# A change to a kernel

A Trainium2 kernel in Tile. Each change is traced through the code before it is run; then its result is given, and at the end why.

## The inputs

From the reference program:

~~~python
D_MODEL = 2048
BATCH = 1
SEQ = 512
DEPTH = 1
CHUNK = 64
Q_BLOCK = 128
EPS = 1e-6
CONV_WIDTH = 1024
CONV_K = 3
MLA_HEADS = 16
Q_LORA = 512
KV_LORA = 512
QK_NOPE = 128
QK_ROPE = 64
V_HEAD = 128
MLA_WIDTH = MLA_HEADS * V_HEAD
ROPE_THETA = 10000.0
MEM_TOKENS = 256
MEM_HEADS = 4
MEM_HEAD_DIM = 256
MEM_WIDTH = MEM_HEADS * MEM_HEAD_DIM
IN_SPLITS = (
    CONV_WIDTH, CONV_WIDTH, CONV_WIDTH, CONV_WIDTH,
    Q_LORA, KV_LORA, QK_ROPE, MLA_WIDTH,
    MEM_WIDTH, MEM_WIDTH,
    D_MODEL, D_MODEL, D_MODEL,
)
IN_WIDTH = sum(IN_SPLITS)
kernel_name = "hybrid_conv_mla_memory_block"
_drawn_inputs = setup_inputs
def setup_inputs(seed: int = 0) -> dict:
    key = jax.random.key(seed)
    ks = jax.random.split(key, 24)
    f32 = jnp.float32
    def w(k, shape, fan_in):
        return jax.random.normal(k, shape, f32) * (fan_in ** -0.5)
    def gain(k, shape):
        return 1.0 + 0.02 * jax.random.normal(k, shape, f32)
    x = jax.random.normal(ks[0], (BATCH, SEQ, D_MODEL), f32)
    offsets = jax.random.randint(ks[1], (BATCH, 1), 0, 64, dtype=jnp.int32) * CHUNK
    positions = (offsets + jnp.arange(SEQ, dtype=jnp.int32)[None, :]).astype(jnp.int32)
    mem = jax.random.normal(ks[2], (BATCH, MEM_TOKENS, D_MODEL), f32)
    L = DEPTH
    return {
        "x": x,
        "positions": positions,
        "mem": mem,
        "norm_g": gain(ks[3], (L, D_MODEL)),
        "w_in": w(ks[4], (L, D_MODEL, IN_WIDTH), D_MODEL),
        "conv_w": w(ks[5], (L, CONV_K, CONV_WIDTH), CONV_K),
        "w_conv_out": w(ks[6], (L, CONV_WIDTH, D_MODEL), CONV_WIDTH),
        "mla_q_norm_g": gain(ks[7], (L, Q_LORA)),
        "w_uq": w(ks[8], (L, Q_LORA, MLA_HEADS * (QK_NOPE + QK_ROPE)), Q_LORA),
        "mla_kv_norm_g": gain(ks[9], (L, KV_LORA)),
        "w_ukv": w(ks[10], (L, KV_LORA, MLA_HEADS * (QK_NOPE + V_HEAD)), KV_LORA),
        "mla_qn_nope_g": gain(ks[11], (L, QK_NOPE)),
        "mla_qn_rope_g": gain(ks[12], (L, QK_ROPE)),
        "mla_kn_nope_g": gain(ks[13], (L, QK_NOPE)),
        "mla_kn_rope_g": gain(ks[14], (L, QK_ROPE)),
        "w_mla_out": w(ks[15], (L, MLA_WIDTH, D_MODEL), MLA_WIDTH),
        "mem_norm_g": gain(ks[16], (L, D_MODEL)),
        "w_mem_kv": w(ks[17], (L, D_MODEL, 2 * MEM_WIDTH), D_MODEL),
        "mem_qn_g": gain(ks[18], (L, MEM_HEAD_DIM)),
        "mem_kn_g": gain(ks[19], (L, MEM_HEAD_DIM)),
        "w_mem_out": w(ks[20], (L, MEM_WIDTH, D_MODEL), MEM_WIDTH),
        "w_o": w(ks[21], (L, D_MODEL, D_MODEL), D_MODEL),
    }
def setup_inputs(seed=0):
    import zlib
    import numpy as np
    out = dict(_drawn_inputs(seed))
    spreads = {}
    factors = {'norm_g': 4.709,
     'mla_q_norm_g': 42.467,
     'mla_kv_norm_g': 50.678,
     'mla_qn_nope_g': 48.624,
     'mla_qn_rope_g': 64.0,
     'mla_kn_nope_g': 49.142,
     'mla_kn_rope_g': 64.0,
     'mem_norm_g': 43.198,
     'mem_qn_g': 44.11,
     'mem_kn_g': 46.175}
    for name, (base, spread) in spreads.items():
        noise = np.random.default_rng([zlib.crc32(name.encode()), seed]).standard_normal(out[name].shape)
        drawn = base * np.exp(spread * noise) if base else spread * noise
        out[name] = __import__('jax').numpy.asarray(drawn.astype(out[name].dtype))
    for name, factor in factors.items():
        out[name] = (out[name] * factor).astype(out[name].dtype)
    return out
~~~

## The kernel

This version passes the check below. Parts that the changes do not touch are left out, as marked.

~~~python
from collections import defaultdict
from contextlib import ExitStack
import numpy as np
import concourse.bacc as bacc
import concourse.bass as bass
import concourse.tile as tile
from concourse import mybir
from concourse.bass_utils import run_bass_kernel_spmd
F32 = mybir.dt.float32
F32R = mybir.dt.float32r
I32 = mybir.dt.int32
AF = mybir.ActivationFunctionType
# ... lines 13 to 28 left out
KC = 2
# ... lines 30 to 66 left out
def body(ctx, tc, a, out):
# ... lines 68 to 84 left out
    def split(src, hi, lo, g=None):
        act.activation(hi, src, AF.Copy, scale=1.0 if g is None else g)
        if g is None:
            vec.tensor_tensor(out=lo, in0=src, in1=r32(hi), op=ALU.subtract)
        else:
            vec.scalar_tensor_tensor(out=lo, in0=src, scalar=g, in1=r32(hi),
                                     op0=ALU.mult, op1=ALU.subtract)
    def load_w(src, n, cut=False):
# ... lines 93 to 95 left out
        for c in range(0, KC * n, step):
            nc.sync.dma_start(raw[:, c:c + step], src[:, c:c + step])
# ... lines 98 to 113 left out
    def dense(src, n, xT, mode, tag, nblk=4):
        banks = [bank(tag) for _ in range(nblk)]
        for _ in dense_steps(banks, src, n, xT, mode):
            pass
        return banks
    def dense_steps(banks, src, n, xT, mode, before=None, nk=None, fine=False, cut=False, ahead=()):
        raws = {}
        nblk, nch = len(banks), (nk or len(xT)) // KC
        for c in range(nch):
            if c in ahead:
                raws.update({i: load_w(src[i], n) for i in ahead if i not in raws})
            if before is not None:
                before(c)
            raw = raws[c] if c in raws else load_w(src[c], n, cut and c == 0)
# ... lines 128 to 149 left out
    def transpose4(src, tag="aux"):
        b = bank(tag)
        for i, s in enumerate(src):
# ... lines 153 to 234 left out
    for grp in range(4):
# ... lines 236 to 352 left out
        res = [block()[1] for _ in range(4)]
# ... lines 354 to 358 left out
    def latent(banks, src, n, mode="T"):
        for _ in dense_steps(banks, src, n, hT, mode):
# ... lines 361 to 402 left out
    def rotate(eng, src, ta, tb, ct, st):
        lo_, hi_ = slice(0, HALF), slice(HALF, 64)
        eng.tensor_tensor(out=ta, in0=src, in1=ct, op=ALU.mult)
        eng.tensor_tensor(out=tb[..., lo_], in0=src[..., hi_], in1=st[..., lo_], op=ALU.mult)
        eng.tensor_tensor(out=tb[..., hi_], in0=src[..., lo_], in1=st[..., hi_], op=ALU.mult)
# ... lines 408 to 487 left out
    first = project(0, res0, "aux")
# ... lines 489 to 506 left out
    def attend(head, h, qrb, kn, vs, qn, qd):
        def feat(src, tag, gcol):
            b = transpose4(src)
# ... lines 510 to 587 left out
    for grp in range(NG):
# ... lines 589 to 612 left out
    class Chunk:
        def __init__(self, us, prep, mm, lead=2, pre=None):
            self.us, self.prep, self.mm, self.pre, self.done = us, prep, mm, pre, []
            self.lead, self.first = lead, 3
            self.index = len(plan)
            plan.append(self)
    plan, at, phases = [], defaultdict(list), defaultdict(list)
    todo, spare, force, patient = [], [], set(), set()
    now, seq = [-3], [0]
    def later(delay, us, fn):
        seq[0] += 1
        todo.append((now[0] + delay, seq[0], us, fn))
    room_of = {"y": 4, "r0": 1, "r1": 1, "m": 8}
    used = defaultdict(int)
    def when(c, tag, fn):
        def hook():
            if used[tag] >= room_of[tag]:
                when(now[0] + 1, tag, fn)
            else:
                used[tag] += 1
                fn()
        at[c].append(hook)
    def in_turn(tag, loads):
        def hook():
            while loads and loads[0][0] <= now[0] and used[tag] < room_of[tag]:
                used[tag] += 1
                loads.pop(0)[1]()
            if loads:
                at[max(loads[0][0], now[0] + 1)].append(hook)
        at[loads[0][0]].append(hook)
# ... lines 643 to 649 left out
    def when_raw(c, n, kind, fn):
        def hook():
            if len(raws_free if kind is None else [k for k in raws_free if k == kind]) < n:
                when_raw(now[0] + 1, n, kind, fn)
            else:
                fn()
        at[c].append(hook)
# ... lines 657 to 659 left out
    def drive():
        n, npre, nprep, room = len(plan), 0, 0, 0.0
        for c in range(-3, n + 6):
            now[0] = c
            for fn in at.pop(c, ()):
# ... lines 665 to 667 left out
            while npre < n and npre - plan[npre].first <= c:
                if plan[npre].pre is not None:
                    plan[npre].pre()
                    room -= 1.22
                npre += 1
            while nprep < n and nprep - plan[nprep].lead <= c:
                plan[nprep].prep()
# ... lines 675 to 678 left out
            while True:
                t = next((t for t in sorted(todo) if t[0] <= c and getattr(t[3], "by", n + 9) <= c), None)
# ... lines 681 to 693 left out
            if 0 <= c < n:
                plan[c].mm()
                for delay, cost, fn in plan[c].done:
                    later(1 + delay, cost, fn)
        assert not todo and not spare and not at and not phases, (todo, spare, at, phases)
# ... lines 699 to 701 left out
    def piece(fn, *tiles, by=None):
# ... lines 703 to 705 left out
        if by is not None:
            run_.by = by
# ... lines 708 to 722 left out
    def plain_group(src, nch, kc, n, xs, early=4, lead=2, tag=None, mode="F", turn=True):
        banks = []
        first = len(plan)
        for c in range(nch):
            hold = {}
            def load(hold=hold, c=c):
                t = take_raw("W")[1].rearrange("p k n -> p (k n)")
                nc.sync.dma_start(t, src[c])
                hold["raw"] = t
            def prep(hold=hold):
# ... lines 733 to 736 left out
            def mm(hold=hold, c=c):
# ... lines 738 to 748 left out
            k = Chunk(5.44, prep, mm, lead)
            when_raw(max(-3, k.index - early), 1, "W", load)
        return first, banks
    PRODUCTS = (("P1", "X", "00"), ("P7", "Y", "T3"), ("P5", "Z", "T1"), ("P6", "W", "T2"),
                ("P2", "X", "10"), ("P4", "Y", "T4"), ("P3", "Z", "11"))
    def pair(t):
        return t.rearrange("p (b t) -> p b t", b=2)
    PLAIN_ORDER = [(n, ch) for n in range(7) for ch in range(2)]
    HALVES_ORDER = [(n, ch) for ch in range(2) for n in range(4)] + PLAIN_ORDER[8:]
    def block_group(src, tokens, consume, loads=(-8, -7, -3, -2), add=None, halves=False):
        first = len(plan)
        w, kinds, bk, sc = {}, {}, {}, {}
        loaded = [0, 2, 4, 1, 3, 5, 6, 7] if halves else list(range(8))
        def load():
            for _ in range(2):
                i = loaded.pop(0)
                kinds[i], t = take_raw()
                w[i] = t.rearrange("p k n -> p (k n)")
                nc.sync.dma_start(w[i], src[i])
        def done_raw(*idx):
            raws_free.extend(kinds[i] for i in idx)
        for d in loads:
            when_raw(max(-3, first + d), 2, None, load)
        def results(name):
# ... lines 773 to 783 left out
                used["r0"] += 1
                sc["r0"] = pres.tile([P, 2, S], F32, tag="r0", name="r0")
                if add is None:
                    act.activation(sc["r0"][:, :, :HS], pair(bk["X"]), AF.Copy)
                else:
                    for nb in range(2):
                        vec.tensor_tensor(out=sc["r0"][:, nb, :HS], in0=bk["X"][:, nb * HS:(nb + 1) * HS],
                                          in1=add[nb][:, :HS], op=ALU.add)
            def c10():
                vec.tensor_tensor(out=sc["r1"][:, :, :HS], in0=pair(bk["Y"]), in1=pair(sc["u"]), op=ALU.add)
            def c01():
                vec.tensor_tensor(out=sc["r0"][:, :, HS:], in0=pair(bk["Z"]), in1=pair(sc["u"]), op=ALU.add)
            def add_u():
                for nb in range(2):
                    cols = slice(nb * HS, (nb + 1) * HS)
                    vec.tensor_tensor(out=sc["u"][:, cols], in0=sc["u"][:, cols], in1=add[nb][:, HS:], op=ALU.add)
                freed("y", 2)
            def add_1():
                for nb in range(2):
                    vec.tensor_tensor(out=sc["r1"][:, nb], in0=sc["r1"][:, nb], in1=add[2 + nb], op=ALU.add)
                freed("y", 2)
            def last(pieces, tag):
                return pieces + [(max(p[0] for p in pieces), 0, lambda: freed(tag))]
            more = [(0, 0.84, add_u), (0, 1.38, add_1)] if add is not None else []
            return {
                "P1": [(0, 0, u)], "P7": [(0, 0, v)],
                "P5": [(0, 0.69, lambda: vec.tensor_tensor(out=sc["v"], in0=bk["Z"], in1=sc["v"], op=ALU.add))],
                "P6": [(0, 0.69, lambda: vec.tensor_tensor(out=sc["u"], in0=bk["W"], in1=sc["u"], op=ALU.add)),
                       (0, 0.69, c11)],
                "P2": [(0, 0 if add is None else 0.84, c00)],
                "P4": [(0, 0.69, c10)] + more + last(consume(1, lambda: sc["r1"]), "r1"),
                "P3": [(0, 0.69, c01)] + last(consume(0, lambda: sc["r0"]), "r0")}[name]
        for n, ch in HALVES_ORDER if halves else PLAIN_ORDER:
                name, bn, xn = PRODUCTS[n]
                hold = {}
                def pre(name=name, ch=ch, hold=hold):
                    w00, w01 = w[ch], w[2 + ch]
                    if name == "P7":
                        hold["s"] = psw.tile([P, KC, 512], F32, tag="s3", name="s3", bufs=2).rearrange("p k n -> p (k n)")
                        vec.tensor_tensor(out=hold["s"], in0=w00, in1=w01, op=ALU.subtract)
                    else:
                        hold["s"] = o = w01 if name == "P5" else w00
                        i0, i1, op = {"P5": lambda: (w01, w[4 + ch], ALU.add), "P6": lambda: (w01, w00, ALU.subtract),
                                      "P3": lambda: (w[6 + ch], w00, ALU.subtract)}[name]()
                        vec.tensor_tensor(out=o, in0=i0, in1=i1, op=op)
                        done_raw(*{"P3": (6 + ch,)}.get(name, ()))
                def prep(name=name, ch=ch, hold=hold):
                    src_ = hold["s"] if "s" in hold else w[{"P1": 0, "P4": 4, "P2": 6}[name] + ch]
                    hi, lo = parts_tile()
                    split(src_, hi, lo)
                    done_raw(*{"P5": (2 + ch,), "P4": (4 + ch,), "P3": (ch,)}.get(name, ()))
                    hold["w"] = tuple(t.rearrange("p (k n) -> p k n", k=4) for t in (hi, lo))
                def mm(ch=ch, bn=bn, xn=xn, hold=hold):
                    opens = bn not in bk
                    if not bk:
                        bk["tag"] = next_tag()[0]
                    if opens:
                        bk[bn] = bank(bk["tag"])
                    hi, lo = hold["w"]
                    for nb in range(2):
                        o = bk[bn][:, nb * HS:(nb + 1) * HS]
                        cols = slice(nb * P, (nb + 1) * P)
                        for kp in range(4):
                            mm3(o, (hi[:, kp, cols], lo[:, kp, cols]), tokens[4 * ch + kp][xn],
                                opens and nb == 0 and kp == 0, ch == 1 and kp == 3, True)
                k = Chunk(2.88, prep, mm, 2, pre if name in ("P7", "P5", "P6", "P3") else None)
                if ch:
                    k.done = results(name)
        return first
    def block_group_t(src, tokens, results, early=6, opening=(), again=False, paired=False):
        first = len(plan)
        w, kinds, bk, sc = {}, {}, {}, {}
        if paired:
            results.keep["kind"] = lambda: bk["tags"]["X"]
        def load(i):
            kinds[i], t = take_raw()
            w[i] = t.rearrange("p k n -> p (k n)")
            nc.sync.dma_start(w[i], src[i])
        order = list(opening)
        order += [(name, ch) for ch in range(len(opening) // 4, 4) for name in ("P1", "P7", "P5", "P6")]
# ... lines 864 to 872 stand in the diff
                used["r0"] += 1
                sc["u"] = pres.tile([P, 2, S], F32, tag="r0", name="u2")
                for tb in range(2):
                    act.activation(sc["u"][:, tb], bk["X"][tb], AF.Copy)
            def v():
                used["r1"] += 1
                sc["v"] = pres.tile([P, 2, S], F32, tag="r1", name="v2")
                for tb in range(2):
                    act.activation(sc["v"][:, tb], bk["Y"][tb], AF.Copy)
            def add(o, i0, i1):
                return [(0, 0.69, piece(lambda tb=tb: vec.tensor_tensor(out=o(tb), in0=i0(tb), in1=i1(tb), op=ALU.add),
                                        by=len(plan) + 9 if i0 is su else end + 1)) for tb in range(2)]
            end = first + max(i for i, (n, _) in enumerate(order) if n == name)
            su, sv = (lambda tb: sc["u"][:, tb]), (lambda tb: sc["v"][:, tb])
            ps = lambda n: lambda tb: bk[n][tb]
            return {"P1": lambda: [(0, 0, piece(u, by=end + 1))], "P7": lambda: [(0, 0, piece(v, by=end + 1))],
                    "P5": lambda: add(sv, ps("Z"), sv),
                    "P6": lambda: add(su, ps("W"), su) + add(sv, su, sv) + results("11", sv, None, None),
                    "P4": lambda: results("10", None, ps("Y"), su),
                    "P2": lambda: results("00", None, ps("X"), None),
                    "P3": lambda: results("01", su, ps("Z"), su)}[name]()
        for name, ch in order:
            bn, xn = {n: (b, x) for n, b, x in PRODUCTS}[name]
            hold = {}
            def pre(name=name, ch=ch, hold=hold):
                w00, w01 = w[ch], w[4 + ch]
# ... lines 899 to 911 stand in the diff
                hold["w"] = tuple(t.rearrange("p (k n) -> p k n", k=KC) for t in (hi, lo))
            def mm(name=name, ch=ch, bn=bn, xn=xn, hold=hold):
                opens = name in ("P1", "P7", "P5", "P6") and ch == 0
                if not bk:
                    t, o = next_tag()
                    bk["tags"] = dict(zip("XYWZ" if paired else "XWYZ", (t, t, o, o)))
                    if not (again or paired):
                        tags[0] += 1
                if opens and bn not in bk:
                    for b in "WZ" if paired and bn == "Z" else bn:
                        bk[b] = [bank(bk["tags"][b]) for _ in range(2)]
                last = name in ("P2", "P3", "P4", "P6")
                for tb in range(2):
                    cols = slice(tb * P, (tb + 1) * P)
                    for k in range(KC):
# ... lines 927 to 933 stand in the diff
    def operands(b0, b1, f):
        d = {"00": (b0[:, 0, :HS], b0[:, 1, :HS]), "T1": (b0[:, 0, HS:], b0[:, 1, HS:]),
             "T3": (f[:, 0, 0], f[:, 1, 0]), "T2": (f[:, 0, 1], f[:, 1, 1]), "T4": (f[:, 0, 2], f[:, 1, 2])}
        if b1 is not None:
            d.update({"10": (b1[:, 0, :HS], b1[:, 1, :HS]), "11": (b1[:, 0, HS:], b1[:, 1, HS:])})
        return d
    pf = None
    def f_tile(p):
        return pf.tile([P, 2, 3, HS], F32R, name=f"f{p}")
    def sums_of(e, o, t1, then=lambda: None):
        t = pres.tile([P, S], F32, tag="u", name="t32")
        t4 = pres.tile([P, HS], F32, tag="v", name="t4", bufs=1)
        vec.tensor_tensor(out=t[:, :HS], in0=o[:, HS:], in1=e[:, HS:], op=ALU.subtract)
        vec.tensor_tensor(out=t1, in0=e[:, HS:], in1=e[:, :HS], op=ALU.subtract)
        vec.tensor_tensor(out=t[:, HS:], in0=t[:, :HS], in1=e[:, :HS], op=ALU.add)
        then()
        vec.tensor_tensor(out=t4, in0=o[:, :HS], in1=t[:, HS:], op=ALU.subtract)
        return t, t4
    def split_sums(t, t4, f):
        split(pair(t), f[:, 0, :2], f[:, 1, :2])
        split(t4, f[:, 0, 2], f[:, 1, 2])
    def build(p, tokens, eo, tag):
        hd = {}
        def sums():
            e, o = hd["eo"] = eo()
            t = hd["t"] = pres.tile([P, S], F32, tag="u", name="t32")
            vec.tensor_tensor(out=t[:, :HS], in0=o[:, HS:], in1=e[:, HS:], op=ALU.subtract)
            vec.tensor_tensor(out=e[:, HS:], in0=e[:, HS:], in1=e[:, :HS], op=ALU.subtract)
            vec.tensor_tensor(out=t[:, HS:], in0=t[:, :HS], in1=e[:, :HS], op=ALU.add)
        def evens():
            hd["f"] = f_tile(p)
            hd["b0"] = block()[0]
            tokens[p] = operands(hd["b0"], None, hd["f"])
            split(hd["eo"][0], hd["b0"][:, 0], hd["b0"][:, 1])
        def forms():
            t4 = pres.tile([P, HS], F32, tag="v", name="t4", bufs=1)
            vec.tensor_tensor(out=t4, in0=hd["eo"][1][:, :HS], in1=hd["t"][:, HS:], op=ALU.subtract)
            split_sums(hd["t"], t4, hd["f"])
        def odds():
            b1 = pht.tile([P, 2, S], F32R, name=f"hU{p + 8}")
            tokens[p] = operands(hd["b0"], b1, hd["f"])
            split(hd["eo"][1], b1[:, 0], b1[:, 1])
            freed(tag)
        return [(1.26, sums), (0.69, evens), (1.53, forms), (0.69, odds)]
    adram = dram.tile([32, P, S], F32, name="adram")
    gdram = dram.tile([48, P, S], F32, name="gdram")
    mdram = dram.tile([KB, P, S], F32, name="mdram")
    mydram = dram.tile([8, P, S], F32, name="mydram")
    def y_tile(src, eng=nc.sync):
        t = pres.tile([P, S], F32, tag="y", name="y", bufs=4)
        eng.dma_start(t, src)
        return t
    ppq, close_q = open_pool("memq", "left")
    heads = {}
    HEADS_IN = ("acc", "aux")
    def query_parts(grp, banks):
        def one(i):
            h, f = divmod(i, 2)
            hd = heads.setdefault(2 * grp + h, {"q": []})
            hi = ppq.tile([P, S], F32R, tag=f"qh{f}", name=f"qh{f}", bufs=2)
            lo = ppq.tile([P, S], F32R, tag=f"ql{f}", name=f"ql{f}", bufs=2)
            split(banks[i], hi, lo, g(G_MQ + f))
            hd["q"].append((hi, lo))
            sq = ppq.tile([P, S], F32, tag=f"sq{f}", name=f"sq{f}", bufs=2)
            act.activation(sq, banks[i], AF.Square)
            if f:
                pool.tensor_tensor(out=hd["sq"], in0=hd["sq"], in1=sq, op=ALU.add)
            else:
                hd["sq"] = sq
        return [(0, 0.75, lambda i=i: one(i)) for i in range(4)]
    def query_scales(grp):
        b = bank(HEADS_IN[grp])
        for h in range(2):
            for i in range(NTB):
                nc.tensor.matmul(b[:, 4 * h + i:4 * h + i + 1], lhsT=heads[2 * grp + h]["sq"][:, i * P:(i + 1) * P],
                                 rhs=one, start=True, stop=True)
        r = rstd_of(b[:, :8], 8, 1.0 / M, ppq)
        rs = ppq.tile([P, 8], F32, tag="rs", name="rs", bufs=2)
        vec.tensor_scalar(out=rs, in0=r, scalar1=MEM_SCALE, scalar2=None, op0=ALU.mult)
        for h in range(2):
# ... lines 1014 to 1056 left out
        hd, (grp, h) = heads[head], divmod(head, 2)
# ... lines 1058 to 1080 left out
    at[0].append(lambda: take(query_parts(0, banks_m)))
# ... lines 1082 to 1084 left out
    def take_memz(first, banks, grp):
        ys = []
        for i in range(4):
            when(max(first + 6, CLOSE), "y", lambda i=i: ys.append(y_tile(mydram[4 * grp + i])))
# ... lines 1089 to 1098 left out
    first, banks_z0 = plain_group(a["w_memz"][0], 8, KC, 512, lambda k: hT[k], lead=1, tag="acc")
# ... lines 1100 to 1109 left out
    at[CLOSE].append(switch)
    take_memz(first, banks_z0, 0)
    first, banks_z1 = plain_group(a["w_memz"][1], 8, KC, 512, lambda k: hT[k])
# ... lines 1113 to 1120 left out
    at[CLOSE].append(x_operands)
    def x_forms(p):
        hold = {}
        def blocks():
# ... lines 1125 to 1129 left out
            for i, k in enumerate((p, p + 8)):
                if p < 2:
                    vec.tensor_tensor(out=eo[:, i], in0=r32(xt[k][:, 0]), in1=r32(xt[k][:, 1]), op=ALU.add)
                else:
                    nc.sync.dma_start(eo[:, i], hdram[k][:, 0])
                    nc.gpsimd.dma_start(out=eo[:, i], in_=hdram[k][:, 1], accum_op=ALU.add)
# ... lines 1136 to 1138 left out
                t1s["tile"] = take_raw("p")[1]
            t1 = t1s["tile"].rearrange("p k n -> p (k n)")[:, (p % 4) * HS:(p % 4 + 1) * HS]
            t1s[p] = t1
            hold["t"] = sums_of(hold["eo"][:, 0], hold["eo"][:, 1], t1)
            hold["f"] = f
            if 2 <= p < 6:
                raws_free.append("p")
            else:
                freed(f"r{p % 2}")
        def parts_():
            split_sums(*hold["t"], hold["f"])
        return blocks, sums, parts_
    def place_t1(p):
        split(t1s[p], xt[p][:, 0, HS:], xt[p][:, 1, HS:])
        if p % 4 == 3:
            raws_free.append("p")
    xf = [x_forms(p) for p in range(8)]
    for p in range(6):
        at[CLOSE].append(xf[p][0]) if p >= 2 else when(CLOSE, f"r{p}", xf[p][0])
    for p in (6, 7):
        when(CLOSE + 1, f"r{p - 6}", xf[p][0])
    for p in range(8):
        at[CLOSE + 1 + p].append(lambda p=p: spare.extend(zip((1.7, 1.1), xf[p][1:])))
        if p % 4 == 3:
            at[CLOSE + 1 + p].append(lambda p=p: spare.extend(
                (0.42, lambda q=q: place_t1(q)) for q in range(p - 3, p + 1)))
    for c, n in ((10, 12), (13, 4), (15, 0)):
        at[first + c].append(lambda n=n: flush_spare(n))
    def conv_rows(cb):
        first = len(plan)
        cu, bz, keep = [None] * NTB, [None] * NTB, {}
        hcols, lcols = slice(HS, 2 * HS), slice(0, HS)
        def mul(o, t):
            vec.tensor_tensor(out=o, in0=t[:, lcols], in1=t[:, hcols], op=ALU.mult)
        def results(name, o, i0, i1):
            out_ = []
            last = dict(by=first + 30)
            for tb in range(2):
                if name == "11":
                    def silu(tb=tb):
                        act.activation(o(tb)[:, hcols], o(tb)[:, hcols], AF.Silu)
                    def gate(tb=tb):
                        keep[tb] = o(tb)
                        bz[2 + tb] = o(tb)[:, lcols]
                        mul(bz[2 + tb], o(tb))
                    out_ += [(0, 0, piece(silu, **last)), (1, 0.42, piece(gate, **last))]
                elif name == "10":
                    hold = {}
                    def sums(tb=tb, hold=hold):
                        used["y"] += 1
                        hold["t"] = pres.tile([P, S], F32, tag="y", name="gy", bufs=4)
                        vec.tensor_tensor(out=hold["t"], in0=i0(tb), in1=i1(tb), op=ALU.add)
                        act.activation(hold["t"][:, hcols], hold["t"][:, hcols], AF.Silu)
                    def gate(tb=tb, hold=hold):
                        bz[tb] = keep[tb][:, hcols]
                        mul(bz[tb], hold["t"])
                        freed("y")
                    out_ += [(0, 0.69, piece(sums, by=first + 24)), (1, 0.42, piece(gate, **last))]
                elif name == "00":
                    def both(tb=tb):
                        if tb == 0:
                            used["y"] += 1
                            keep["cu"] = pres.tile([P, S], F32, tag="y", name="cu", bufs=4)
                        cu[tb] = keep["cu"][:, tb * HS:(tb + 1) * HS]
                        act.activation(cu[tb], i0(tb)[:, hcols], AF.Copy)
                        vec.tensor_tensor(out=cu[tb], in0=i0(tb)[:, lcols], in1=cu[tb], op=ALU.mult)
                    out_ += [(0, 0.42, piece(both, **last))]
                else:
                    def sums(tb=tb):
                        vec.tensor_tensor(out=o(tb), in0=i0(tb), in1=i1(tb), op=ALU.add)
                    def both(tb=tb):
                        cu[2 + tb] = o(tb)[:, lcols]
                        mul(cu[2 + tb], o(tb))
                    out_ += [(0, 0.69, piece(sums, by=first + 28)), (0, 0.42, piece(both, **last))]
            if name == "01":
                out_.sort(key=lambda t: -t[1])
            return out_
        def turn():
            t = keep["kind"]()
            bs = [transpose4([s[:, f * P:(f + 1) * P] for s in b], t) for b in (cu, bz) for f in range(2)]
# ... lines 1219 to 1228 stand in the diff
                        hold["t"] = pres.tile([P, S], F32, tag="y", name="cv", bufs=4)
                        act.activation(hold["t"], bs[f], AF.Copy, scale=g(wc + 2))
                        return
                    cv = hold["t"][:, 2 - n:]
                    vec.scalar_tensor_tensor(out=cv, in0=bs[f][:, :S - 2 + n], scalar=g(wc + n), in1=cv,
                                             op0=ALU.mult, op1=ALU.add)
                def times(f=f, hold=hold):
                    vec.tensor_tensor(out=hold["t"], in0=hold["t"], in1=bs[2 + f], op=ALU.mult)
                    later(1, 0, lambda: stored(f, hold["t"]))
                def stored(f, t):
                    nc.scalar.dma_start(adram[8 + 2 * cb + f], t)
                    freed("y")
                later(0, 0, piece(lambda tap=tap: tap(2), **by))
                later(0, 0.75, piece(lambda tap=tap: tap(1), **by))
                later(0, 0.75, piece(lambda tap=tap: tap(0), **by))
                later(0, 0.69, piece(times, **by))
        phases[first + 31].append(turn)
        results.keep = keep
        return results
    def mlaz_group(grp, first):
        ys = {}
# ... lines 1250 to 1256 stand in the diff
        def consume(half, r):
            out_ = []
            for nb in range(2):
                i = 2 * half + nb
                out_ += [(1, 0, lambda nb=nb: act.activation(r()[:, nb], r()[:, nb], AF.Silu)),
                         (1, 0.69, lambda nb=nb, i=i: gate(r(), nb, i)),
                         (3, 0, lambda nb=nb, i=i: nc.scalar.dma_start(adram[16 + 4 * grp + i], r()[:, nb]))]
            return out_
        return consume
    def gate_group(j0):
        def consume(half, r):
            out_ = []
            for nb in range(2):
                out_ += [(1, 0, lambda nb=nb: act.activation(r()[:, nb], r()[:, nb], AF.Sigmoid)),
                         (2, 0, lambda nb=nb: nc.scalar.dma_start(gdram[j0 + 2 * half + nb], r()[:, nb]))]
            return out_
        return consume
    def rows(j, name, tb):
        return 4 * (2 * j + int(name[0])) + 2 * int(name[1]) + tb
    def gate_rows(n0, grp):
        first = len(plan)
        def results(name, o, i0, i1):
            ts = {}
            def made(tb):
                if o is not None:
                    vec.tensor_tensor(out=o(tb), in0=i0(tb), in1=i1(tb), op=ALU.add) if i0 is not None else None
                    ts[tb] = o(tb)
                    return
                used["y"] += 1
                ts[tb] = pres.tile([P, S], F32, tag="y", name="gy", bufs=4)
                if i1 is None:
                    act.activation(ts[tb], i0(tb), AF.Sigmoid)
                else:
                    vec.tensor_tensor(out=ts[tb], in0=i0(tb), in1=i1(tb), op=ALU.add)
            def sigmoid(tb):
                act.activation(ts[tb], ts[tb], AF.Sigmoid)
            def store(tb):
                nc.scalar.dma_start(gdram[n0 + rows(grp, name, tb)], ts[tb])
                if o is None:
                    freed("y")
                elif tb:
                    freed({"11": "r1", "01": "r0"}[name])
            out_ = [(0, 0 if i1 is None else 0.69, piece(lambda tb=tb: made(tb), by=first + (27 if name == "00" else 28))) for tb in range(2)]
            if not (o is None and i1 is None):
                out_ += [(1, 0, lambda tb=tb: sigmoid(tb)) for tb in range(2)]
            return out_ + [(2, 0, lambda tb=tb: store(tb)) for tb in range(2)]
        return results
    for cb in range(4):
        opening = [(n, ch) for n in ("P1", "P7") for ch in range(4)] if cb == 0 else \
            [("P" + n, int(ch)) for n, ch in zip("11717177", "01021323")]
        opening += [(n, ch) for ch in range(4) for n in ("P5", "P6")]
        block_group_t(a["w_conv"][cb], tx, conv_rows(cb), 5 if cb == 0 else 6, opening, paired=True)
    for grp in range(4):
        block_group(a["w_mlaz"][grp], tx, mlaz_group(grp, len(plan)))
    for grp in range(4):
        block_group(a["w_gconv"][grp], tx, gate_group(16 + 4 * grp))
    for n, nm in ((0, "w_gmem"), (2, "w_gmla")):
        for grp in range(2):
            block_group_t(a[nm][grp], tx, gate_rows(16 * n, grp), again=n == 0 or grp == 0)
    def projection(weights_, n0, gate, result, halves=None, gates=None, mode="F"):
        first = len(plan)
        acts, raws = [], {}
        def load(c):
            t = take_raw("W", "araw")[1]
            for k in range(KC):
                nc.sync.dma_start(t[:, k], adram[n0 + KC * c + k])
            raws[c] = t
        def parts_(n):
            if n < 2:
                t = psw.tile([P, KC, 512], F32R, tag="s3", name="act", bufs=2)
            else:
                t = take_raw("p", "act", F32R)[1]
            split(raws[n // KC][:, n % KC], t[:, 0], t[:, 1])
            if n % KC == KC - 1:
                raws_free.append("W")
            acts.append((t[:, 0], t[:, 1]))
        for c in range(4):
            when_raw(first + (-4, -2, 0, 1)[c], 1, "W", lambda c=c: load(c))
            for k in range(KC):
                at[first + (-2, -1, 1, 2)[c]].append(
                    lambda n=KC * c + k: later(0, 0.69, piece(lambda: parts_(n), lambda: raws.get(n // KC),
                                                              by=first + n // KC - 1)))
        def group(src, nch, kc, n, j, turn=True):
            g0, banks = plain_group(src, nch, kc, n, lambda k: acts[k], early=3, mode=mode, turn=turn)
            sgs = []
            for i in range(n // P):
                c = g0 + nch - 2 if gates is None else first + gates[(j + i) // 2]
                when(c, "y", lambda i=i: sgs.append(y_tile(gdram[gate + j + i], pool)))
# ... lines 1345 to 1347 left out
            at[g0 + nch].append(lambda: acts_done(j, nch))
# ... lines 1349 to 1351 left out
        for grp in range(4):
# ... lines 1353 to 1358 left out
    def mem_result(j, b, sg):
# ... lines 1360 to 1362 left out
        by = dict(by=len(plan) + (j - 12) // 2) if j >= 12 else {}
        return [(0, 0.69, piece(lambda: vec.tensor_tensor(out=sg(), in0=b(), in1=sg(), op=ALU.mult), sg, **by)),
                (1, 0, store)]
    first = projection(a["w_mem_out"], 0, 0, mem_result, mode="T")
    ta = [None] * 8
    for p in range(8):
        def load(p=p):
            eo = pres.tile([P, 2, S], F32, tag=f"r{p % 2}", name="eo")
            for i in range(2):
                nc.sync.dma_start(eo[:, i], adram[16 + p + 8 * i])
            spare.extend(build(p, ta, lambda: (eo[:, 0], eo[:, 1]), f"r{p % 2}"))
        when(first + 3 + 3 * p // 2, f"r{p % 2}", load)
    at[len(plan)].append(flush_spare)
    def mla_rows(grp):
        first = len(plan)
        ys = {}
        def load(name, tb, k):
            ys[name, tb, k] = y_tile((mdram if k else gdram[32:])[rows(grp, name, tb)], pool)
        in_turn("y", [(first + c, lambda name=name, tb=tb, k=k: load(name, tb, k))
                      for c, name in ((12, "11"), (16, "10"), (20, "00"), (24, "01"))
                      for k in range(2) for tb in range(2)])
        def results(name, o, i0, i1):
# ... lines 1385 to 1388 left out
            for tb in range(2):
# ... lines 1390 to 1401 left out
                if i1 is not None:
                    out_.append((0, 0.69, piece(sums, by=end)))
                d = 3 if name == "01" else 0
                out_ += [(d, 0.69, piece(gate, y(tb, 0), **({} if inx else dict(by=end)))),
# ... lines 1406 to 1414 left out
    for grp in range(2):
# ... lines 1416 to 1419 left out
    TIMES, FORMS, ADDED = (5, 5, 8, 8, 12, 12, 14, 16), (7, 7, 10, 10, 12, 12, 14, 21), (0, 1, 2, 3, 7)
    def conv_result(j, b, sg):
        p = j // 2
        m = lambda: ms[p][:, j % 2] if p in ms else None
        def add():
            if p in ADDED:
                nc.gpsimd.dma_start(out=m(), in_=sg(), accum_op=ALU.add)
# ... lines 1427 to 1430 left out
        out_ = [(TIMES[p], 0.69, piece(lambda: vec.tensor_tensor(out=sg(), in0=b(), in1=sg(), op=ALU.mult), sg,
                                       by=conv_first + TIMES[p] + 1)),
                (TIMES[p], 0 if p in ADDED else 0.69, piece(add, m, by=conv_first + TIMES[p] + 1))]
        if j % 2:
            for n, (cost, fn) in enumerate(build(p, to, lambda: (ms[p][:, 0], ms[p][:, 1]), "r1" if p == 7 else "m")):
                out_ += [(FORMS[p], cost, piece(fn, by=need + n // 3))]
        return out_
    ASKED, TURNED = (0, 3, 7, 11), (3, 7, 10, 13)
    def turn_sums(n):
        hold, bs = [], []
# ... lines 1441 to 1447 left out
        def turn():
            t = ("aux", "acc")[(tags[0] + 1) % 2]
            for f in range(4):
# ... lines 1451 to 1454 left out
                later(0, 0, piece(lambda f=f: copy(f), by=first + TURNED[n]))
# ... lines 1456 to 1465 left out
        at[first + ASKED[n]].append(ask)
# ... lines 1467 to 1471 left out
    def out_group(grp, early):
        first = len(plan)
        xs = {}
        def load(name, tb):
            n, t = int(name[0]), int(name[1])
            xs[name, tb] = y_tile(a["xrow"][2 * t + tb][:, 1024 * grp + 512 * n:1024 * grp + 512 * (n + 1)], pool)
        for c, name in ((9, "11"), (13, "10"), (18, "00"), (20, "01")):
            for tb in range(2):
                when(first + c, "y", lambda name=name, tb=tb: load(name, tb))
        def results(name, o, i0, i1):
# ... lines 1482 to 1492 left out
            for tb in range(2):
# ... lines 1494 to 1499 left out
                elif name == "01":
                    out_ += [(0, 0.69, piece(lambda tb=tb: add(i0, i1, tb), by=first + 28))]
                else:
                    out_ += [(0, 0.69, piece(lambda tb=tb: add(i0, y, tb), x,
                                             by=first + (27 if name == "00" else 20)))]
# ... lines 1505 to 1518 left out
        opening = [(name, ch) for names in (("P1",), ("P7",), ("P5", "P6")) for ch in range(3) for name in names]
        block_group_t(a["w_o"][grp], to, results, early, () if grp else opening, again=grp == 0)
# ... lines 1521 to 1607 left out
~~~

## The check

Each version is built for the chip and then run in the instruction-level simulator with its race detector on. The run must end, and the outputs must be finite and agree with the reference within bounds. A version can fail by a data race, a semaphore race, a deadlock, NaN or inf, wrong values, a read of memory that it has not written, or a refusal by the build. The simulator fills memory that was never written with NaN and refuses most reads of bytes that still belong to an earlier tile. Tile gives a tile its slot at its first write; tiles of one tag take their slots in the order in which the code first writes them, while other ready work may be reordered; a deadlock over slots is found when the kernel is built. The race detector takes semaphore waits and drains, with what follows from them, as order. Queue order serves between TensorE's matmuls and transposes, except in the row-tile case below; on another engine it does not order a compute instruction's write after an earlier compute instruction's read, whatever the distance. It also counts as data races, when nothing orders them, two engines on one PSUM bank and 32-partition quadrant, reads included; two matmuls from different row tiles of one tiling mode into one bank and quadrant; and two Pool instructions in which different Q7 cores both read or both write the same 16 partitions, the cores being counted from each operand's start partition. A wait on an engine's compute instruction covers its earlier compute instructions. Most reads of SBUF or PSUM bytes last written under another tensor's name are refused, padding included.

## Change 1, to the kernel above

~~~diff
--- before.py
+++ after.py
@@ -864,9 +864,10 @@
         order += [("P4", ch) for ch in range(4)]
         order += [(name, ch) for ch in range(4) for name in ("P2", "P3")]
         for i, (name, ch) in enumerate(order):
-            b = ("P1", "P7", "P5", "P2").index(name) if name in ("P1", "P7", "P5", "P2") else None
+            first_use = ("P1", "P7", "P4" if paired else "P5", "P2")
+            b = first_use.index(name) if name in first_use else None
             if b is not None:
-                d = max(i - (0, 1, 1, 0)[b] - early, -3 if early < 6 else -9)
+                d = max(i - (0, 1, 0 if paired else 1, 0)[b] - early, -3 if early < 6 else -9)
                 when_raw(max(-3, first + d), 1, None, lambda i=4 * b + ch: load(i))
         def after(name):
             def u():
@@ -899,13 +900,16 @@
                 if name == "P7":
                     hold["s"] = psw.tile([P, KC, 512], F32, tag="s3", name="s3", bufs=2).rearrange("p k n -> p (k n)")
                     vec.tensor_tensor(out=hold["s"], in0=w00, in1=w01, op=ALU.subtract)
+                    if paired:
+                        at[now[0] + 1].append(
+                            lambda: nc.gpsimd.dma_start(out=w01, in_=src[8 + ch], accum_op=ALU.add))
                 else:
                     hold["s"] = o = w01 if name == "P5" else w00
                     i0, i1, op = {"P5": lambda: (w01, w[8 + ch], ALU.add), "P6": lambda: (w01, w00, ALU.subtract),
                                   "P3": lambda: (w[12 + ch], w00, ALU.subtract)}[name]()
                     vec.tensor_tensor(out=o, in0=i0, in1=i1, op=op)
             def prep(name=name, ch=ch, hold=hold):
-                src_ = hold["s"] if "s" in hold else w[{"P1": 0, "P4": 8, "P2": 12}[name] + ch]
+                src_ = hold["s"] if "s" in hold else w[{"P1": 0, "P5": 4, "P4": 8, "P2": 12}[name] + ch]
                 hi, lo = parts_tile()
                 split(src_, hi, lo)
                 raws_free.extend(kinds[i] for i in {"P5": (4 + ch,), "P4": (8 + ch,), "P3": (ch, 12 + ch)}.get(name, ()))
@@ -927,7 +931,7 @@
                         x = tokens[KC * ch + k][xn]
                         mm3(bk[bn][tb], (x[0][:, cols], x[1][:, cols]), tuple(t[:, k] for t in hold["w"]),
                             opens and k == 0, ch == 3 and k == KC - 1, True)
-            k = Chunk(2.72, prep, mm, 2, pre if name in ("P7", "P5", "P6", "P3") else None)
+            k = Chunk(2.72, prep, mm, 2, pre if name in ("P7", "P6", "P3") or name == "P5" and not paired else None)
             if ch == 3:
                 k.done = after(name)
         return first
@@ -1219,10 +1223,10 @@
             freed("y")
             freed("r0")
             freed("r1")
-            by = dict(by=first + 33)
             for f in range(2):
                 hold = {}
                 wc = G_CONV + 3 * (2 * cb + f)
+                by = dict(by=first + 33 + f)
                 def tap(n, f=f, hold=hold, wc=wc):
                     if n == 2:
                         used["y"] += 1
@@ -1250,7 +1254,7 @@
         def load(i):
             ys[i] = y_tile(ydram[4 * grp + i])
         for i in (2, 3, 0, 1):
-            when(first + 6, "y", lambda i=i: load(i))
+            when(first + (6 if grp else 9), "y", lambda i=i: load(i))
         def gate(r, nb, i):
             vec.tensor_tensor(out=r[:, nb], in0=r[:, nb], in1=ys[i], op=ALU.mult)
             freed("y")
~~~

### Trace

1. The diff in order.
   - Load schedule in `block_group_t`: for `paired`, the tiles `w[8+ch]` are requested from P4's index rather than P5's, with offset 0 instead of 1. This touches `raws_free`, `kinds` and `w`.
   - P7's `pre`: for `paired`, a hook is added at `now[0] + 1` that issues a gpsimd DMA adding `src[8 + ch]` into `w01`.
   - `prep`: the source table gains `"P5": 4`.
   - `Chunk`: a paired P5 has no `pre`.
   - `turn` in `conv_rows`: the deadline `by` becomes `first + 33 + f`.
   - `mlaz_group`: the group 0 y loads move from `first + 6` to `first + 9`.

2. Index arithmetic of the loads. In a paired block, `first_use = ("P1","P7","P4","P2")`, so b is 0 to 3 and `4*b+ch` gives 0-3, 4-7, 8-11 and 12-15. P4 still maps to 8+ch, the tile that P4's `prep` reads. Unpaired blocks evaluate to the old tuple and old offsets.

3. Is `w[8+ch]` loaded before P4's `prep`? The opening has 16 entries in every conv block: 8 of P1/P7 and 8 of P5/P6. P4 therefore sits at 16 to 19 and P2/P3 at 20 to 27.
   - cb=0 has `early` 5: requests at 11, 12, 13, 14; `prep` with lead 2 at 14, 15, 16, 17.
   - cb>0 has `early` 6: requests at 10 to 13, with the same preps.
   - There are three or four steps of margin, if a raw is free.

4. Does the later request collide with other raw users? For cb>0, nominal requests for w00 and w01 end at index 0, with 8 held. The old w11 requests came at 1, 3, 5, 7, while P5 preps free w01 at 6, 8, 10, 12, so the old nominal count reached 11. The new count stays at 8, falls to 7 at step 6 and 6 at step 8, is about 6 at step 10 (one freed, one taken), and is 8 by 13.
   - At 14 both versions hold four w00 and four w11. P2 requests (14, 16, 18, 20), P4 frees (14 to 17) and P3 frees (19, 21, 23, 25) are unchanged.
   - Hence the requests of the following block, or of `mlaz` at its -8, -7, -3, -2, meet the same count.
   - In cb=0 the x-form sums that call `take_raw("p")` run no later than conv step 7 (`first + 15` with eight chunks in the z1 group). Steps 2 to 7 now have fewer raws taken. P2's first request there is at 15, after w11's last at 14.
   - The body of `take_raw` is left out. The printed counts only shrink during the changed interval, so the question closes.

5. Does the accumulate hook run, and with the right objects? `pre` runs inside `drive` with `now[0] = c`, and the hook goes to `at[c+1]`, which is popped next step. `w01` and `ch` are locals of that `pre` call, so there is no late-binding mistake. For cb=0, P7 ch has index 4+ch, its `pre` runs at 1+ch and the hook at 2+ch. The last, ch=3, is hooked at 5. Nothing is left in `at` for the final assert.

6. Does P7 still see the old w01? Its `vec.tensor_tensor(... in0=w00, in1=w01, op=ALU.subtract)` is written at c, and the DMA that changes `w01` at c+1. The dependency tracker orders the DMA after that read and after the sync load that wrote `w01`. The Trainium skill's DMA page warns that an accumulate reads its destination and writes it later, and that an earlier DMA's semaphore must be waited for. The load and the accumulate both name `w01`, and Tile generates those waits from the overlap, so no unguarded access appears.

7. Do P5 and P6 see the sum? For cb=0, P5 ch is at 8+2ch, with `prep` at 6, 8, 10, 12; P6 ch is at 9+2ch, with `pre` (`first` = 3) at 6, 8, 10, 12. The hooks are at 2, 3, 4, 5. For cb>0, P7 has indices 2, 4, 6, 7, `pre` at -1, 1, 3, 4 and hooks at 0, 2, 4, 5. Every hook precedes its readers.
   - Within step 6, `drive` runs hooks, then `pre`, then `prep`. P6's `w01 - w00` is therefore written before P5's `prep` returns the tile with `"P5": (4 + ch,)`.
   - P5's operand is w01+w11, P6 gives w01+w11-w00, and P3 subtracts that from w[12+ch]. These are the old expressions.

8. Is w00 consumed in the right order? P1's `prep` reads it at index-2, which for cb>0 is -2, -1, 1, 3. P7's `pre` reads it, and P6 first overwrites it at 6. Closed.

9. Does a paired P5 find its source? With `pre` None, `"s"` is absent from `hold`, so the table gives `w[4 + ch]`. Unpaired P5 keeps its `pre`: `name in (...) or name == "P5" and not paired` parses as intended, and its `hold["s"]` wins over the new entry.

10. Is the DMA legal? The Trainium skill's DMA page ties accumulate to SWDGE from GpSimd, which is the queue used. The destination is an SBUF raw and the source is the same DRAM slice form that `nc.sync.dma_start(w[i], src[i])` loads, a sync queue that cannot cast, so dtypes match. Each row is 1024 fp32 elements, below the 2048 that the page gives as CCE maximum. Each element is named once.

11. Could the Pool queue form a cycle? The accumulate waits for a load and for a vector subtraction written before it. The vector instructions that need it (P6 and P5's split) and the scalar ones (P5's split) are written later. All waits point backwards in the written order, so no ring forms.

12. The new deadline. `turn` runs at first+31, which is step 3 of the next block; the f=0 taps are due by 5 and the f=1 taps by 6. Could the four transposed banks be needed earlier? The next paired block opens its "WZ" banks at P5, index 8, after 6. X and Y open at 0 and 2 (P7's place), and the transposes at 3 use `keep["kind"]()`. The definition of `next_tag` is left out, but those openings are unmoved. For the last block, `mlaz` opens banks at 0, 2, 4, 6, all from one tag. Before the change the transposed banks were already live from 3 to 5, across the openings at 0, 2 and 4. Could the opening at 6 now meet a live bank? Four banks of a tag are filled by X, Y, Z, W; sharing the tag with the four transposes would already have overfilled it at step 3, so the tags differ.

13. The y slots. `tap(2)` adds to `used["y"]` without testing room. Its latest step for f=1 is now 6 of `mlaz`. With loads still at 6, hooks would run first and could take all four slots, leaving a fifth claim. The loads for grp 0 are now at 9, after both cv claims, and `when` retries while `used` is 4. In the conv blocks the next y claims come from "10", whose P4 ends at 19, far past 6.

14. Are the y tiles then late for `gate`? P4's second half is at index 11, so its gate comes no earlier than 13; P3's is at 13 and its gate no earlier than 16. Requests at 9 in the order 2, 3, 0, 1 serve both; even with both cv slots still counted, two load at 9 and the rest follow the stores.

15. Late binding of `by`: it is rebuilt inside the `f` loop before the four `later` calls and expanded at once. Taps 2, 1, 0 and `times` keep one deadline and ascending sequence numbers per f.

16. Weighing. No fault was met. The riskiest access is the read-modify-write of `w01`, placed between P7's subtraction and P6's read. It closes by `at[now[0] + 1]` against P6's `pre` at step 6 or later, with tracked dependencies. The remaining uncertainty lies in the omitted raw and room bookkeeping; a paired P5 no longer costs 1.22 of room, which only lets pieces run earlier. The forecast is a pass.

Verdict before the run: it passes the check (chance of passing: 86 in 100).

### Result

The version passed the check. It also gave the right result on a Trainium2 chip.

## Why change 1 passed

A near version deadlocked:

~~~text
DeadlockException: Deadlock detected!
Tile cv_10113 (needed by I-10114, InstActivation from kernel.py::1234) is waiting for a slot of tag 'y' of pool 'res' (bufs=4); all of that tag's slots are held by cv_10068, y_10099, y_10101, y_10103.
If the tiles on a line above must be live at the same time, raise bufs= for their tag or give some of them another tag.
  line 1608, in kernel: with tile.TileContext(nc, schedule_with_timeline_sim=True) as tc, ExitStack() as ctx:
~~~

From that version to this one:

~~~diff
--- before.py
+++ after.py
@@ -1255,5 +1255,5 @@
             ys[i] = y_tile(ydram[4 * grp + i])
         for i in (2, 3, 0, 1):
-            when(first + 6, "y", lambda i=i: load(i))
+            when(first + (6 if grp else 9), "y", lambda i=i: load(i))
         def gate(r, nb, i):
             vec.tensor_tensor(out=r[:, nb], in0=r[:, nb], in1=ys[i], op=ALU.mult)
~~~

The tightest place is tag "y", `bufs=4`, where the last conv block meets `mlaz_group` 0. The change gives the second `tap(2)` the deadline `first + 33 + f`, which is step 6 of the next block, since a conv block has 28 chunks. `tap(2)` does `used["y"] += 1` without testing room; `when`, which places these loads, tests it, as does `in_turn`.

With loads requested at `first + 6`, the hooks of step 6 run before the taps. One `cv` is already counted, so three loads bring the count to four and the fourth load retries. Then `tap(2)` for f=1 claims a fifth slot. The near run's message lists exactly these holders: `cv_10068`, `y_10099`, `y_10101`, `y_10103`, with `cv_10113` waiting in I-10114, an activation. The `y` tiles are released only by later gates. The first `cv` is released by `nc.scalar.dma_start`, written after that activation on the same engine, so likely it sat behind it.

`when(first + (6 if grp else 9), ...)` puts the loads after both claims, and `when` then counts them. Before the change both taps were due by step 5, so loads at 6 already saw both `cv` tiles counted. The deciding rule comes from the code and the message: an unchecked claim that the holders' releases sit behind must precede the checked ones or be tested too, unless the slots suffice for all that are live at the same time.

The trace in hindsight. The forecast was right. Step 13 decided it: it found the unchecked `used["y"]` claim, the loads at 6 and the cure at 9. Its "could take all four slots" is false: one `cv` is already counted by step 5, so three loads fit, as the message lists. Step 14's "its gate no earlier than 16" is false: P3 ends at index 13 and `later(1 + delay, ...)` with delay 1 gives 15; requests at 9 still serve. Step 12's "across the openings at 0, 2 and 4" is false: only the opening at 4 falls between steps 3 and 5; its conclusion stands, since the banks opened at 0 and 2 were still live at 3. Step 16 ranked the accumulate on `w01` as riskiest, while the near run broke on the y slots. Steps 4, 12 and 16 rested partly on left-out `take_raw`, `next_tag` and room code. The pass settles those doubts for this build, and the chip run gave the right result.

To carry over. When a deadline moves later for a piece that claims a tile slot without testing room, list every checked claim of that tag at or before the new step. Place those loads after it, or count that the slots suffice for all of them.
